# A change to a kernel

A Trainium2 kernel in raw Bass. Each change is traced through the code before it is run; then its result is given, and at the end why.

## The inputs

From the reference program:

~~~python
D_MODEL = 1024
BATCH = 1
SEQ = 512
DEPTH = 2
DEC_BATCH = 8
DEC_SEQ = 4
PAST_LEN = 4096
PAGE_SIZE = 128
MIX_WIDTH = D_MODEL
H_GLA = 4
DV_GLA = (MIX_WIDTH // 2) // H_GLA
DK_GLA = DV_GLA // 2
GATE_RANK = 16
GATE_TEMP = 16.0
H_RET = 4
DK_RET = (MIX_WIDTH // 2) // H_RET
DV_RET = DK_RET
D_FF = ((8 * D_MODEL // 3 + 127) // 128) * 128
CHUNK = 64
ROPE_BASE = 10000.0
EPS = 1e-6
PROJ_SIZES = (H_GLA * DK_GLA, H_GLA * DK_GLA, H_GLA * DV_GLA, H_GLA * DV_GLA, GATE_RANK,
              H_RET * DK_RET, H_RET * DK_RET, H_RET * DV_RET, H_RET * DV_RET)
PROJ_COLS = sum(PROJ_SIZES)
kernel_name = "hymba_gla_retnet_macaron_step"
_drawn_inputs = setup_inputs
def setup_inputs(seed: int = 0) -> dict:
    key = jax.random.key(seed)
    ks = jax.random.split(key, 16)
    f = jnp.float32
    nrm = lambda k, shape, s: jax.random.normal(k, shape, f) * s
    return {
        "x_prompt": nrm(ks[0], (BATCH, SEQ, D_MODEL), 1.0),
        "x_sample": nrm(ks[1], (DEC_BATCH, DEC_SEQ, D_MODEL), 1.0),
        "state_gla": nrm(ks[2], (DEPTH, DEC_BATCH, H_GLA, DK_GLA, DV_GLA), 2.0),
        "state_ret": nrm(ks[3], (DEPTH, DEC_BATCH, H_RET, DK_RET, DV_RET), 2.0),
        "norm_g": 1.0 + nrm(ks[4], (DEPTH, 6, D_MODEL), 0.05),
        "w1_gu": nrm(ks[5], (DEPTH, D_MODEL, 2 * D_FF), D_MODEL ** -0.5),
        "w1_down": nrm(ks[6], (DEPTH, D_FF, D_MODEL), D_FF ** -0.5),
        "w2_gu": nrm(ks[7], (DEPTH, D_MODEL, 2 * D_FF), D_MODEL ** -0.5),
        "w2_down": nrm(ks[8], (DEPTH, D_FF, D_MODEL), D_FF ** -0.5),
        "w_in": nrm(ks[9], (DEPTH, D_MODEL, PROJ_COLS), D_MODEL ** -0.5),
        "w_a2": nrm(ks[10], (DEPTH, GATE_RANK, H_GLA * DK_GLA), GATE_RANK ** -0.5),
        "b_a": nrm(ks[11], (DEPTH, H_GLA * DK_GLA), 0.1),
        "gn_gla": 1.0 + nrm(ks[12], (DEPTH, H_GLA * DV_GLA), 0.05),
        "gn_ret": 1.0 + nrm(ks[13], (DEPTH, H_RET * DV_RET), 0.05),
        "w_out": nrm(ks[14], (DEPTH, MIX_WIDTH, D_MODEL), MIX_WIDTH ** -0.5),
    }
def setup_inputs(seed=0):
    import zlib
    import numpy as np
    out = dict(_drawn_inputs(seed))
    spreads = {}
    factors = {}
    for name, (base, spread) in spreads.items():
        noise = np.random.default_rng([zlib.crc32(name.encode()), seed]).standard_normal(out[name].shape)
        drawn = base * np.exp(spread * noise) if base else spread * noise
        out[name] = __import__('jax').numpy.asarray(drawn.astype(out[name].dtype))
    for name, factor in factors.items():
        out[name] = (out[name] * factor).astype(out[name].dtype)
    return out
~~~

## The kernel

This version passes the check below. Parts that the changes do not touch are left out, as marked.

~~~python
from contextlib import ExitStack
import concourse.bass as bass
from concourse import mybir
F32 = mybir.dt.float32
F32R = mybir.dt.float32r
U8 = mybir.dt.uint8
ALU = mybir.AluOpType
ACT = mybir.ActivationFunctionType
AX = mybir.AxisListType
P = 128
EPS = 1e-6
LN_EXP = "natural_log_exp_and_others"
GATE_TEMP = 16.0
SPLIT_SLOTS = 4
UNITS = 4
UNIT_KT = 8
CH = 128
# ... lines 18 to 31 left out
def trunk_kernel(nc, x_prompt, x_sample, state_gla, state_ret, norm_g, w1_gu, w1_down, w2_gu, w2_down,
# ... lines 33 to 36 left out
    TP, D = x_prompt.shape[1:]
# ... lines 38 to 48 left out
    NCH = TP // CH
# ... lines 50 to 65 left out
    RET_K = RET_Q + HR * DKR
    RET_V = RET_K + HR * DKR
    RET_G = RET_V + HR * DV
    IN_GROUPS = (("qk_a", 0), ("q_r", RET_Q), ("k_r", RET_K), ("v_a", GLA_V), ("v_r", RET_V),
                 ("g_a", GLA_G), ("g_r", RET_G))
    NIN = 1 + UNITS * len(IN_GROUPS)
    UP_GROUPS, DOWN_GROUPS, OUT_GROUPS = KF // 2, KD, KD // UNITS
    UP = (0, UP_GROUPS + DOWN_GROUPS + len(IN_GROUPS) + OUT_GROUPS)
    DOWN = (UP[0] + UP_GROUPS, UP[1] + UP_GROUPS)
    WIN = DOWN[0] + DOWN_GROUPS
    WOUT = WIN + len(IN_GROUPS)
    GROUPS = DOWN[1] + DOWN_GROUPS
    NL = len(LEVELS)
    SCAN_SLOT = 5
    STEPS = ["q", "k"] + list(range(NL))
    STEP_SLOTS = [6, 8, 10, 12, 14, 15, 16, 17, 18, 19]
    DIFF_SLOT = dict(zip(STEP_SLOTS, STEPS))
    PROD_SLOT = dict(zip(STEP_SLOTS[1:], STEPS))
    SCORE_SLOT = {t + 1: s for t, s in PROD_SLOT.items() if s not in ("q", "k")}
    SCORE_SLOT.update({21: NL, 22: NL + 1})
    TAKE_SLOT = {t + 1: n for t, n in SCORE_SLOT.items()}
    DIAG_SLOT = STEP_SLOTS[-1] + 1
    ROT0 = 1 + UNITS
    V_LAST = 5 * UNITS
    G0 = V_LAST + 1
    S = NCH
    QUADS = P // TS
    KR, KG = HR * P, QT * P
    IN_ORDER = (1, 2, 3, 0) + tuple(range(4, NIN))
    IN_BANK = [6, 0, 2, 4] + [2 * (t % 2) for t in range(4, NIN)]
# ... lines 96 to 102 stand in the diff
    BACK_BANKS = ((2, 3), (5, 7), (1, 3), (5, 7), (1, 3))
    BACK_S_AT = 6
    DELTAS_BEHIND = {1: (0, 1), 2: (2, 3), 3: (4,), 4: (5, 6), 5: (7,)}
    UPDATE_ORDER = tuple(range(HG, HA)) + tuple(range(HG))
    with ExitStack() as ctx:
        def sb(name, shape, dt=F32):
            return ctx.enter_context(nc.sbuf_tensor(name, shape, dt))
        def sem(name):
            return ctx.enter_context(nc.semaphore(name))
        def sig(name, per_layer):
            return Signal(sem(name), per_layer)
        def overlay(*tensors):
            out = []
            with ExitStack() as place:
                for name, shape, dt in tensors:
                    out.append(place.enter_context(nc.sbuf_tensor(name, shape, dt)))
            return out
        x = sb("x", [P, KD, T])
        raw = sb("raw", [P, UNITS, UNIT_KT, P])
        w_hi = sb("w_hi", [P, SPLIT_SLOTS, UNIT_KT // 2, P], F32R)
        w_lo = sb("w_lo", [P, SPLIT_SLOTS, UNIT_KT // 2, P], F32R)
        cst = sb("cst", [P, consts.shape[1]])
        msk = sb("msk", [P, masks.shape[1]], U8)
        rstd_pre = sb("rstd_pre", [P, T])
        acc = sb("acc", [P, T])
        sq = sb("sq", [P, 2, T])
        tmp = sb("tmp", [P, 2, T])
        vecs = sb("vecs", [P, NV])
        chunk_decay = sb("chunk_decay", [P, QT, NCH + NS])
        s_gla = sb("s_gla", [P, 2, 2, QT, DV])
# ... lines 133 to 137 left out
        ret_state, gla_state, v_gla_s, v_split, k_split = overlay(
            ("ret_state", [P, HR, NS, DV], F32), ("gla_state", [P, QT, NS, DV], F32),
            ("v_gla_s", [TS, HG, P], F32), ("v_split", [P, HA, P], F32R),
            ("k_split", [P, HR * P + QT * P], F32R))
# ... lines 142 to 146 left out
        x_tok, vec_rows, mask_rows = overlay(("x_tok", [P, NCH + 1, D], F32), ("vec_rows", [P, P], F32),
                                             ("mask_rows", [P, masks.shape[1]], F32))
        y_tok, = overlay(("y_tok", [P, NCH + 1, D], F32))
        (qk_a, b_cum, e_buf, k_lvl, _, q_dec, k_dec, v_t, g_t, q_r, k_r, a_gla, a_gla_s, a_ret_s,
         w_a2_sb) = overlay(
# ... lines 152 to 158 left out
            ("a_gla", [P, 2, NCH, 2, CH], F32),
# ... lines 160 to 203 left out
        tables_loaded, masks_loaded, x_loaded = sem("tables_loaded"), sem("masks_loaded"), [sem(f"x_loaded{i}") for i in range(NCH)]
# ... lines 205 to 209 left out
        split_ready = [sem(f"split_ready{i}") for i in range(SPLIT_SLOTS)]
        split_used = [sem(f"split_used{i}") for i in range(SPLIT_SLOTS)]
# ... lines 212 to 237 left out
        NSTEP = NCH + 1
        turned, v_tok_ready, k_tok_ready = sig("turned", NSTEP + 1), sig("v_tok_ready", NCH), sig("k_tok_ready", NCH)
        qd_ready, q_zeroed, q_masked = sig("qd_ready", NCH - 1), sig("q_zeroed", 1), sig("q_masked", 1)
        ret_scores, a_ret_ready = sig("ret_scores", NSTEP), sig("a_ret_ready", NSTEP)
        state_delta, state_ready = sig("state_delta", NCH), sig("state_ready", NCH)
# ... lines 243 to 248 left out
        v_high, v_low = sig("v_high", 2), sig("v_low", 2)
        v_masked, s_delta, s_updated = sig("v_masked", HA), sig("s_delta", HA), sig("s_updated", HA)
# ... lines 251 to 260 left out
        def wait(eng, signal, l, i):
            eng.wait_ge(signal.sem, signal.at(l, i))
# ... lines 263 to 301 left out
        def _(sp):
            sp.dma_start(cst[:, 0:cc["cos"][0]], consts[:, 0:cc["cos"][0]]).then_inc(loaded, 16)
            for c_ in range(NCH // 2):
                sp.dma_start(x_tok[:, c_, :], x_prompt[0, c_ * P:(c_ + 1) * P, :]).then_inc(x_loaded[c_], 16)
            def unit(g, u, rows, kt):
                sp.wait_ge(split_ready[split_slot(u, 1)], 2 * g + (u // 2 + 1))
                sp.sem_inc(units_issued, 1)
# ... lines 309 to 318 left out
                with sp.Fori(0, DOWN_GROUPS) as m:
                    k_parts(l * GROUPS + DOWN[f] + m, w_down, l, bass.ds(m * P, P), DOWN_KT)
            with sp.Fori(0, DEPTH) as l:
                ffn(l, 0, w1_gu, w1_down)
                for j, (_, col) in enumerate(IN_GROUPS):
                    for u in range(UNITS):
                        unit(l * GROUPS + (WIN + j), u, w_in[l, :, col + u * P:col + (u + 1) * P], KD)
                for j in range(OUT_GROUPS):
                    for u in range(UNITS):
                        unit(l * GROUPS + (WOUT + j), u, w_out[l, :, j * (UNITS * P) + u * P:j * (UNITS * P) + (u + 1) * P], KD)
                    if j == 0:
                        sp.wait_ge(in_read.sem, l * NIN + NIN)
                        for h in range(HR):
                            sp.dma_start(ret_state[:, h, :, :], state_ret[l, :, h].rearrange("b k v -> k b v"))\
                                .then_inc(states_loaded, 16)
                        for q in range(QT):
                            sp.dma_start(gla_state[:, q, :, :], state_gla[l, :, 2 * q:2 * q + 2]
                                         .rearrange("b p k v -> (p k) b v")).then_inc(states_loaded, 16)
                ffn(l, 1, w2_gu, w2_down)
            y_rows = y_prompt[0].rearrange("(c p) d -> p c d", p=P)
            sp.wait_ge(y_copied, 4)
            sp.dma_start(y_rows[:, 0:2, :], y_tok[:, 0:2, :]).then_inc(stored, 16)
            sp.wait_ge(y_copied, 6)
            sp.dma_start(y_rows[:, 2:4, 0:W], y_tok[:, 2:4, 0:W]).then_inc(stored, 16)
            sp.wait_ge(y_copied_dve, 2)
            sp.dma_start(y_rows[:, 2:4, W:2 * W], y_tok[:, 2:4, W:2 * W]).then_inc(stored, 16)
            sp.wait_ge(y_copied, 7)
            sp.wait_ge(y_copied_dve, 3)
            sp.dma_start(y_sample.rearrange("b t d -> (b t) d"), y_tok[0:TS, NCH, :]).then_inc(stored, 16)
            sp.wait_ge(stored, 4 * 16)
# ... lines 349 to 359 stand in the diff
                    hi, lo = weight_place(u, half, k0, n, u in keep, own.get(u))
                    pool.wait_ge(hi_split, g * (2 * UNITS) + (i + 1))
                    pool.tensor_tensor(lo, raw[:, u, k0:k0 + n, :], hi.bitcast(F32), ALU.subtract)\
                        .then_inc(split_ready[split_slot(u, half)], 1)
            def spread_sample(l):
                wait(pool, in_read, l, NIN - 1)
                for n, src, dst in ((HA, v_t, v_spread), (HR, k_r, k_spread[:, 0:HR, :]), (QT, k_dec, k_spread[:, HR:HR + QT, :])):
                    o = pool.tensor_copy(dst.rearrange("p h (o t) -> p h o t", o=QUADS),
                                         src[:, :, TP:T].rearrange("p h (o t) -> p h o t", o=1).broadcast_to([P, n, QUADS, TS]))
                o.then_inc(rows_spread.sem, 1)
            def mask_queries(l):
                pool.wait_ge(tables_loaded, 16)
                wait(pool, o_ready, l, NCH - 2)
                pool.sem_inc(mask_begun, 1)
                pool.memset(acc[:, :], 0.0)
                pool.memset(v_tok[:, 0], 0.0).then_inc(q_zeroed.sem, 1)
                wait(pool, q_zeroed, l, 0)
                q_decay = c("q_decay").rearrange("p (h b t) -> p h b t", h=HR, b=1)[:, :, :, 0:DS]
                for n, src, dst in ((QT, q_dec, q_gla_s), (HR, q_r, q_ret_s)):
                    for b0, nb in ((0, NS - 1), (NS - 1, 1)):
                        t0, at, step_ = TP + b0 * DS, b0 * (TS + DS), (TS + DS if nb > 1 else DS)
                        scale = q_decay if n == HR else ones[:, 0:n * DS].rearrange("p (h b t) -> p h b t", h=n, b=1)
                        o = pool.tensor_tensor(
                            dst[:, :, at:at + nb * step_].rearrange("p h (b t) -> p h b t", b=nb)[:, :, :, 0:DS],
                            src[:, :, t0:t0 + nb * DS].rearrange("p h (b t) -> p h b t", b=nb),
                            scale.broadcast_to([P, n, nb, DS]), ALU.mult)
                o.then_inc(q_masked.sem, 1)
            for l in range(DEPTH):
                for f in range(2):
                    group(l * GROUPS + UP[f], FULL_KT, UNIT_ORDER if l or f else PAIR_ORDER, own=THIRD_OWN)
# ... lines 390 to 406 left out
        def _(pe):
            for s in range(SPLIT_SLOTS):
                pe.sem_inc(split_used[s], 1)
            def wait_split(g, u, half):
                pe.wait_ge(split_ready[split_slot(u, half)], 2 * g + (u // 2 + 3))
# ... lines 412 to 445 left out
            def turn_others():
                pe.wait_ge(sample_loaded, 16)
                pe.wait_ge(vec_ready, 1)
                for d in range(KD):
                    mm = pe.transpose(ps[:, 1, d * TS:(d + 1) * TS], x_tok[0:TS, NCH, d * P:(d + 1) * P], ident[0:TS, 0:TS])
                mm.then_inc(x_turned, 1)
                for c_ in range(NCH // 2, NCH):
                    pe.wait_ge(x_loaded[c_], 16)
# ... lines 454 to 482 left out
            def ffn(l, f):
# ... lines 484 to 486 left out
                elif l == 0:
                    keep_clock_up(WARM_UP, 2)
# ... lines 489 to 567 left out
            def level_scores(l, n):
# ... lines 569 to 574 left out
                for c_ in range(NCH):
# ... lines 576 to 582 left out
                if m < DS:
                    wait(pe, scores_taken, l, n - 1)
                    pe.sem_inc(sample_begun, 1)
# ... lines 586 to 591 left out
            def diagonal_scores(l, sample):
                wait(pe, diag_prod, l, 0)
                wait(pe, scores_taken, l, NL if sample else NL - 1)
                pe.sem_inc(sample_begun, 1)
# ... lines 596 to 601 left out
            def turn(l, c_):
# ... lines 603 to 607 left out
                elif c_ == 1:
                    wait(pe, o_normed, l, 0)
                elif c_ == 2:
# ... lines 611 to 622 left out
            def turn_sample(l, part):
                b0 = BANK0[S]
                if part == 0:
                    wait(pe, rows_spread, l, 0)
                    wait(pe, o_normed, l, NCH - 2)
                else:
                    wait(pe, o_gated, l, NCH - 3)
                for h in range(HG):
                    pe.transpose(ps[:, b0 + part, h * P:(h + 1) * P], v_spread[:, part * HG + h, :], ident)
                for i in range(QT if part else HR):
                    mm = pe.transpose(ps[:, b0 + 2 + part, i * P:(i + 1) * P], k_spread[:, part * HR + i, :], ident)
                mm.then_inc(turned.sem, 1)
            def scores(l, c_):
                t0, n, b0 = c_ * CH, (TS if c_ == S else CH), BANK0[c_]
                if c_ == S:
                    b0 = BANK0[NCH - 1] + 1
                    wait(pe, state_ready, l, NCH - 1)
# ... lines 640 to 646 left out
                if c_ == S:
# ... lines 648 to 679 left out
            def back(l, c_):
                n = TS if c_ == S else CH
# ... lines 682 to 685 left out
                elif c_ < S:
                    wait(pe, state_ready, l, c_)
                    if c_ == NCH - 1:
                        wait(pe, a_ret_ready, l, S)
# ... lines 690 to 696 left out
            def out_sample(l, heads):
                if heads[0] == 0:
                    wait(pe, q_masked, l, 0)
                    pe.wait_ge(states_loaded, l * STATE_LOADS + STATE_LOADS)
                    pe.sem_inc(sample_begun, 1)
                    wait(pe, v_low, l, 0)
                    wait(pe, k_decayed, l, 0)
                if heads[0] == HG:
                    wait(pe, v_low, l, 1)
                    wait(pe, a_ret_ready, l, S)
                def place(h):
                    a, i = out_slot(h)
                    return ps[0:TS, BANK0[S] + 2 * a, i * DV:(i + 1) * DV]
                for h in heads:
                    pe.matmul(place(h), a_gla_s[:, h % 2, h // 2, :] if h < HG else a_ret_s[:, h - HG, :],
                              v_gla_s[:, h, :] if h < HG else v_ret_s[:, h - HG, :], start=True, stop=False)
                for b in range(NS):
                    for h in heads:
                        if h < HG:
                            rows = slice(h % 2 * DKG, (h % 2 + 1) * DKG)
                            queries, state = q_gla_s[rows, h // 2, b * TS:(b + 1) * TS], gla_state[rows, h // 2, b, :]
                        else:
                            queries, state = q_ret_s[:, h - HG, b * TS:(b + 1) * TS], ret_state[:, h - HG, b, :]
                        mm = pe.matmul(place(h), queries, state, start=False, stop=(b == NS - 1))
                if heads[-1] == HA - 1:
                    mm.then_inc(o_ready.sem, 1)
            def sample_delta(l, i):
                h = UPDATE_ORDER[i]
                wait(pe, v_masked, l, i)
                if i == 0:
                    wait(pe, k_low, l, 0)
                if i >= 2:
                    wait(pe, s_updated, l, i - 2)
                else:
                    wait(pe, o_gated, l, S - 1)
                tile = HR + h // 2 if h < HG else h - HG
                keys = k_split[:, tile * P:(tile + 1) * P]
                for a in range(2):
                    mm = pe.matmul(ps[:, 2 * (i % 2) + a, :], keys,
                                   v_by_batch(i)[:, a * NS // 2:(a + 1) * NS // 2, :], start=True, stop=True)
                mm.then_inc(s_delta.sem, 1)
            def step(l, kind, c_):
                if kind == "turn":
                    turn(l, c_)
                elif kind == "scores":
                    scores(l, c_)
                else:
                    out(l, c_)
            def mixing_tail(l):
                back(l, 1)
                turn(l, 2)
                turn(l, 3)
                scores(l, 2)
                out(l, 2)
                scores(l, 3)
                out(l, 3, range(0, 2))
# ... lines 753 to 763 stand in the diff
                g = l * GROUPS + WOUT
                for half, k0, n in half_units(KD):
                    for j in range(2):
                        wait_split(g, j, half)
                    for k in range(n):
                        if k0 + k == BACK_S_AT:
                            back(l, S)
                        wait(pe, ol_ready, l, k0 + k)
                        for j in range(2):
                            s = split_slot(j, half)
                            products(w_hi[:, s, k, :], w_lo[:, s, k, :], o_hi, o_lo, k0 + k, 4 + 2 * j, k0 + k == 0,
                                     k0 + k == KD - 1, parts=(0,))
                for j in range(2):
                    for half, k0, n in half_units(KD):
                        s = split_slot(j, half)
                        for k in range(n):
                            wait(pe, ol_ready, l, 2 * HA + k0 + k)
                            mm = products(w_hi[:, s, k, :], w_lo[:, s, k, :], o_hi, o_lo, k0 + k, 4 + 2 * j, k0 + k == 0,
                                          k0 + k == KD - 1, parts=(1,))
                        mm.then_inc(split_used[s], 1)
            def out_projection(l):
                first_out_pair(l)
                for m in range(1, KD - 2):
                    if m > 1:
                        wait(pe, y_read, l, Y_AT[1] + m - 2)
                        unit(l * GROUPS + (WOUT + m // UNITS), m % UNITS, KD, o_hi, o_lo, 0, 4 + 2 * (m % 2), True, True)
                    for i in DELTAS_BEHIND[m]:
                        sample_delta(l, i)
                last_out_tiles(l)
            def last_out_tiles(l):
                g = l * GROUPS + (WOUT + OUT_GROUPS - 1)
                def slots_free(u):
                    for half in range(2):
                        pe.sem_inc(split_used[split_slot(u, half)], 1)
# ... lines 798 to 823 left out
            for c_ in range(NCH // 2):
                pe.wait_ge(x_loaded[c_], 16)
# ... lines 826 to 871 left out
        def _(act):
            def pre_high(l, q, a, k):
                wait_x(act, l, q, a, k)
                act.activation(xs_hi[:, k, TOK[a]], x[:, k, TOK[a]], ACT.Copy, scale=gain(l, 2 * q, k))\
                    .then_inc(xh_ready.sem, 1)
            def pre_square(l, q, j):
                act.activation(x_sq[:, 2 * j:2 * j + 2, :], x[:, 2 * j:2 * j + 2, :], ACT.Square).then_inc(xsq_ready.sem, 1)
            def root(dst, src, i, log_sig, ready_sig, l):
                act.activation(dst, src, ACT.Ln, bias=eps, scale=1.0 / D).then_inc(log_sig.sem, 1)
                wait(act, log_sig, l, i)
                act.activation(dst, dst, ACT.Exp, scale=-0.5).then_inc(ready_sig.sem, 1)
            def post_root(l, q, a):
                wait(act, post_sum, l, 2 * q + a)
                root(acc[:, TOK[a]], bank_part(4, a), 2 * q + a, post_log, post_ready, l)
            def split_high(g, u, kts, halves_of=(0, 1), keep=False, own=None):
                for half in halves_of:
                    if half == 0:
                        act.wait_ge(raw_ready[u], g * 16 + 16)
                    _, k0, n = half_units(kts[u])[half]
                    if not keep and own is None:
                        act.wait_ge(split_used[split_slot(u, half)], 2 * g + (u // 2 + 1))
                    hi, _ = weight_place(u, half, k0, n, keep, own)
                    act.activation(hi, raw[:, u, k0:k0 + n, :], ACT.Copy).then_inc(hi_split, 1)
            def split_in(l, t):
                if t < NIN:
                    split_high(l * GROUPS + (WIN + (t - 1) // UNITS), (t - 1) % UNITS, FULL_KT)
                else:
                    split_high(l * GROUPS + WOUT, t - NIN, FULL_KT)
            def first_group(l, q):
                return l * GROUPS + (UP[0], WIN, UP[1])[q]
# ... lines 902 to 911 stand in the diff
                if (l, q) in STATS_BEHIND:
                    post_root(*STATS_BEHIND[l, q], 1)
                if q != 2:
                    split_high(g, 2, FULL_KT, own=w_third)
                for k in range(KD):
                    pre_high(l, q, 1, k)
                    if k % 4 == 3:
                        pre_square(l, q, k // 2 - 1)
                        pre_square(l, q, k // 2)
                split_high(g, 3, FULL_KT)
                if q != 1:
                    split_high(g + 1, 0, FULL_KT)
                if q == 0:
                    act.dma_start(a_raw[:, :, :], w_in[l, :, A_LO:A_LO + GR].rearrange("(k p) m -> p k m", p=P))\
                        .then_inc(a_loaded, 16)
                elif q == 1:
                    for i in range(2):
                        act.dma_start(w_a2_sb[i * GR:(i + 1) * GR, :], w_a2[l]).then_inc(w_a2_loaded, 16)
                wait(act, pre_sum, l, q)
                for cols, place in STATS_PLACE:
                    o = act.activation(rstd_pre[:, cols], place, ACT.Ln, bias=eps, scale=1.0 / D)
                o.then_inc(pre_log.sem, 1)
                wait(act, pre_log, l, q)
                act.activation(rstd_pre[:, :], rstd_pre[:, :], ACT.Exp, scale=-0.5).then_inc(pre_ready.sem, 1)
            def up_pair(l, f, i, next_kts, units=((0, 1), (2, 3))):
                for par in range(2):
                    at = l * gate_scaled.per + i * 2 + (f * KF + par + 1)
                    act.wait_ge(gate_scaled.sem, at)
                    act.activation(tmp[:, 0, :], tmp[:, 0, :], ACT.Silu).then_inc(gate_silu.sem, 1)
                    act.wait_ge(h_prod.sem, at)
# ... lines 942 to 956 left out
            def split_before(l, q, g0, m):
# ... lines 958 to 960 left out
                elif m + 2 == KD - 1:
                    split_high(g0 + (m + 2) // UNITS, (m + 2) % UNITS, FULL_KT, (0,), own=w_fourth)
            def split_behind(l, q, g0, m):
# ... lines 964 to 967 left out
                elif m + 2 < KD - 1:
                    split_high(g0 + (m + 2) // UNITS, (m + 2) % UNITS, FULL_KT, own=w_third if m + 2 == KD - 2 else None)
                elif m + 2 < KD:
# ... lines 971 to 978 left out
            def post_norm(l, q, g0, last_unit, after_tile=None):
# ... lines 980 to 991 left out
                if q == 1:
# ... lines 993 to 1003 left out
                    for k in range(AHEAD_OF_6):
                        pre_high(l, 2, 0, k)
# ... lines 1006 to 1015 left out
                if not last:
                    for k in range(KD // 2):
                        pre_high(l + q // 2, (q + 1) % 3, 0, k)
# ... lines 1019 to 1032 left out
            def act_step(l, kind, c_):
                n, b0 = TS if c_ == S else CH, BANK0[c_]
                if kind == "turn":
                    wait(act, turned, l, c_)
                    if c_:
                        wait(act, state_delta, l, c_ - 1)
                    if c_ >= 2:
                        wait(act, o_ready, l, c_ - 2)
                    for i in range(2):
                        act.activation(v_tok[:, c_ % 2, 4 * i:4 * i + 4, :],
                                       ps[:, b0 + i, :].rearrange("p (h v) -> p h v", v=DV), ACT.Copy)
                    act.activation(k_tok[:, KR:KR + KG], ps[:, b0 + 3, 0:KG], ACT.Copy).then_inc(v_tok_ready.sem, 1)
                elif kind == "squares":
                    wait(act, o_ready, l, c_)
                    for a in range(2):
                        o = act.activation(sq[0:n, a, 0:4 * DV], ps[0:n, b0 + 2 * a, :], ACT.Square)
                    o.then_inc(o_sq.sem, 1)
                elif kind == "root":
                    if c_ < 2:
                        act.preload_act_table_set(LN_EXP)
                    wait(act, o_ms, l, c_)
                    act.activation(rms[0:n, 1, :], rms[0:n, 0, :], ACT.Ln, bias=eps[0:n], scale=1.0 / DV)\
                        .then_inc(o_log.sem, 1)
                    wait(act, o_log, l, c_)
                    act.activation(rms[0:n, 0, :], rms[0:n, 1, :], ACT.Exp, scale=-0.5).then_inc(o_root.sem, 1)
                    if c_ < 2:
                        act.preload_act_table(ACT.Silu)
# ... lines 1060 to 1065 left out
            def take_sample(l, part):
                wait(act, turned, l, S + part)
                bank = ps[:, BANK0[S] + part, :].rearrange("p (h v) -> p h v", v=DV)
                act.activation((v_gla_s, v_ret_s)[part][:, :, :], bank[0:TS], ACT.Copy)
                act.activation(v_split[:, HG * part:HG * part + HG, :], bank, ACT.Copy).then_inc(v_high.sem, 1)
            def take_sample_keys(l):
                act.activation(k_split[:, KR:KR + KG], ps[:, BANK0[S] + 3, 0:KG], ACT.Copy)
                wait(act, k_decayed, l, 0)
                act.activation(k_split[:, 0:KR], tmp[:, 0, 0:KR], ACT.Copy).then_inc(k_high.sem, 1)
            def store_prompt_states(l):
                last = NCH - 1
# ... lines 1077 to 1082 left out
            def high_outputs(l, part):
                if part == 0:
                    wait(act, first_gated, l, 0)
                wait(act, o_gated, l, (0, NCH - 2, S - 1)[part])
# ... lines 1087 to 1092 left out
            def store_sample_state(l, i):
# ... lines 1094 to 1098 left out
                elif h % 2:
# ... lines 1100 to 1108 left out
            act.dma_start(x_tok[0:TS, NCH, :], x_sample.rearrange("b t d -> (b t) d")).then_inc(sample_loaded, 16)
# ... lines 1110 to 1116 left out
            for c_ in range(NCH // 2, NCH):
                act.wait_ge(x_loaded[c_ - NCH // 2], 16)
                act.dma_start(x_tok[:, c_, :], x_prompt[0, c_ * P:(c_ + 1) * P, :]).then_inc(x_loaded[c_], 16)
            for l in range(DEPTH):
# ... lines 1121 to 1135 left out
                for t in range(SCAN_SLOT, NIN):
                    if t == NIN - 1:
                        act_step(l, "squares", 1)
                        act_step(l, "root", 1)
                        copy_first(l)
                    split_in(l, t + 2)
                    if ROT0 <= t < ROT0 + 2 * HR:
                        swap_halves(l, t)
                    if t in DIFF_SLOT:
                        s = DIFF_SLOT[t]
                        if s == "q":
                            wait(act, b_ready, l, 0)
                            act.activation(e_buf[:, :, :], b_cum[:, :, :], ACT.Exp, scale=1.0 / GATE_TEMP)\
                                .then_inc(exp_ready.sem, 1)
                        else:
                            n = 0 if s == "k" else 1 + s
                            wait(act, diff_ready, l, n)
                            act.activation(e_buf[:, :, :], e_buf[:, :, :], ACT.Exp, scale=1.0 / GATE_TEMP)\
                                .then_inc(exp_ready.sem, 1)
                    if t == G0 - 1:
                        act.preload_act_table(ACT.Silu)
                    if t >= G0:
                        wait(act, in_read, l, t)
                        act.activation(g_t[:, t - G0, :], g_t[:, t - G0, :], ACT.Silu).then_inc(silu_done.sem, 1)
                    if t in IN_SLOT_STEPS:
                        kind, c_ = IN_SLOT_STEPS[t]
                        for part in HALF_STEPS.get(kind, (kind,)):
                            act_step(l, part, c_)
                act_step(l, "turn", 2)
                act.preload_act_table_set(LN_EXP)
                act_step(l, "turn", 3)
                act_step(l, "squares", 2)
# ... lines 1168 to 1175 stand in the diff
                high_outputs(l, 1)
                act_step(l, "squares", S)
                act_step(l, "root", S)
                high_outputs(l, 2)
                post_norm(l, 1, l * GROUPS + WOUT, out_unit, after_tile=store_behind)
                pre_norm(l, 2, AHEAD_OF_6)
                up(l, 1)
                post_norm(l, 2, l * GROUPS + DOWN[1], down_unit)
            for n, (chunks, half) in enumerate(((range(0, 2), 0), (range(0, 2), 1), (range(2, 4), 0))):
                act.wait_ge(y_turned, n + 1)
                for c_ in chunks:
                    act.activation(y_tok[:, c_, half * W:(half + 1) * W], ps[:, 2 * c_ + half, :], ACT.Copy)\
                        .then_inc(y_copied, 1)
            act.wait_ge(y_turned, 5)
            act.activation(y_tok[0:TS, NCH, 0:W], ps[0:TS, 0, :], ACT.Copy).then_inc(y_copied, 1)
            act.wait_ge(states_stored, DEPTH * STATE_DMAS)
        @block.vector
        def _(dve):
            def pre_low(l, q, a, k):
                wait(dve, xh_ready, l, (2 * q + a) * KD + k)
                dve.scalar_tensor_tensor(out=xs_lo[:, k, TOK[a]], in0=x[:, k, TOK[a]], scalar=gain(l, 2 * q, k),
                                         in1=xs_hi[:, k, TOK[a]].bitcast(F32), op0=ALU.mult, op1=ALU.subtract)\
                   .then_inc(xs_ready.sem, 1)
            def add_x_squares(l, q):
                for n, (to, frm, size, ready, step) in enumerate(((0, 2, 2, 1, None), (4, 6, 2, 3, None), (0, 4, 2, None, 1),
                                                                  (0, 1, 1, None, 2))):
                    if ready is not None:
                        wait(dve, xsq_ready, l, q * KP + ready)
                    if step is not None:
                        wait(dve, xsq_step, l, q * KP + step)
# ... lines 1206 to 1304 left out
            def products(l, s):
# ... lines 1306 to 1308 left out
                if s == "q":
                    dve.tensor_copy(chunk_decay[:, :, 0:NCH], e_buf[:, :, CH - 1:TP:CH])
                    dve.tensor_copy(chunk_decay[:, :, NCH:NCH + NS], e_buf[:, :, TP + DS - 1:T:DS])
                    dve.tensor_tensor(q_dec[:, :, :], queries, e_buf[:, :, :], ALU.mult).then_inc(prod_ready.sem, 1)
                elif s == "k":
# ... lines 1314 to 1325 left out
            def take_scores(l, n):
# ... lines 1327 to 1330 left out
                for p in range(2):
                    if n < NL:
# ... lines 1333 to 1335 left out
                        o = dve.copy_predicated(
                            a_gla[:, p].rearrange("p c x (n h m) -> p (c x) n h m", h=2, m=m)[:, :, :, 1, :],
                            mask.rearrange("p (x n m) -> p x n m", x=1, m=m).broadcast_to([P, 2 * NCH, nb, m]),
                            ps[:, 4 + 2 * (n % 2) + p, :].rearrange("p (x n m) -> p x n m", x=2 * NCH, m=m))
# ... lines 1340 to 1347 left out
                    elif n == NL:
                        mask = msk[:, NL * (CH // 2):NL * (CH // 2) + CH].rearrange("p (x t) -> p x t", x=1)
                        for hh in range(QT):
                            o = dve.copy_predicated(a_gla[:, p, :, hh, :], mask.broadcast_to([P, NCH, CH]),
# ... lines 1352 to 1357 left out
            def turn_keys(l, c_):
                wait(dve, turned, l, c_)
                if 0 < c_ < S:
                    wait(dve, state_delta, l, c_ - 1)
                kt, decay = (tmp[:, 0, 0:KR], c("k_decay_s")) if c_ == S else (k_tok[:, 0:KR], c("k_decay"))
# ... lines 1363 to 1365 left out
                o.then_inc((k_decayed if c_ == S else k_tok_ready).sem, 1)
            def low_values(l, part):
                wait(dve, v_high, l, part)
                low, heads = slice(P // 2, P), slice(HG * part, HG * part + HG)
                dve.tensor_tensor(v_split[low, heads, :], ps[low, BANK0[S] + part, :].rearrange("p (h v) -> p h v", v=DV),
                                  v_split[low, heads, :].bitcast(F32), ALU.subtract).then_inc(v_low.sem, 1)
            def low_keys(l):
                wait(dve, k_high, l, 0)
                for at in (TS, 3 * TS):
                    low = slice(at, at + TS)
                    dve.tensor_tensor(k_split[low, 0:KR], tmp[low, 0, 0:KR], k_split[low, 0:KR].bitcast(F32), ALU.subtract)
                    o = dve.tensor_tensor(k_split[low, KR:KR + KG], ps[low, BANK0[S] + 3, 0:KG],
                                          k_split[low, KR:KR + KG].bitcast(F32), ALU.subtract)
                o.then_inc(k_low.sem, 1)
            def decay_scores(l, c_):
                t0 = c_ * CH
                wait(dve, ret_scores, l, c_)
                if c_ == S:
                    dve.tensor_tensor(a_ret_s.rearrange("p h t -> p (h t)"), ps[0:TS, BANK0[NCH - 1] + 1, 0:HR * TS],
# ... lines 1385 to 1390 left out
                if 0 < c_ < S:
# ... lines 1392 to 1419 left out
            def sum_squares(l, c_):
                n = TS if c_ == S else CH
# ... lines 1422 to 1426 left out
            def norm_outputs(l, c_):
                n = TS if c_ == S else CH
                wait(dve, o_root, l, c_)
                if c_:
                    wait(dve, o_turned, l, c_ - 1)
                for a in range(2):
                    o = dve.tensor_tensor(o_tok[0:n, 4 * a:4 * a + 4, :],
                                          ps[0:n, BANK0[c_] + 2 * a, :].rearrange("p (h v) -> p h v", v=DV),
                                          rms[0:n, 0, 4 * a:4 * a + 4].rearrange("p (h v) -> p h v", v=1)
                                          .broadcast_to([n, 4, DV]), ALU.mult)
                o.then_inc(o_normed.sem, 1)
            def gate_outputs(l, c_):
                t0, n = c_ * CH, TS if c_ == S else CH
                wait(dve, silu_done, l, HA - 1)
                if c_ == 0:
                    wait(dve, first_copied, l, 0)
                    for a in range(2):
                        v = v_t[:, 4 * a:4 * a + 4, 0:CH]
                        o = dve.tensor_tensor(v, v, g_t[:, 4 * a:4 * a + 4, 0:CH], ALU.mult)
                    o.then_inc(first_gated.sem, 1)
                    return
                wait(dve, o_turned, l, c_)
                for a in range(2):
                    o = dve.tensor_tensor(v_t[:, 4 * a:4 * a + 4, t0:t0 + n],
                                          ps[:, BACK_BANKS[c_][a], 0:4 * n].rearrange("p (h t) -> p h t", t=n),
                                          g_t[:, 4 * a:4 * a + 4, t0:t0 + n], ALU.mult)
                o.then_inc(o_gated.sem, 1)
            def low_outputs(l, part):
                for h in range(HA):
                    wait(dve, oh_ready, l, part * HA + h)
                    dve.scalar_tensor_tensor(out=o_lo[:, h, CONV[part]], in0=v_t[:, h, CONV[part]], scalar=head_gain(l, h),
                                             in1=o_hi[:, h, CONV[part]].bitcast(F32), op0=ALU.mult, op1=ALU.subtract)\
                       .then_inc(ol_ready.sem, 1)
            def mask_values(l, i):
                h = UPDATE_ORDER[i]
                if i >= 2:
                    wait(dve, s_delta, l, i - 2)
                dve.tensor_tensor(v_by_batch(i), v_split[:, h:h + 1, :].bitcast(F32).broadcast_to([P, NS, DV]),
                                  c("batch_mask").rearrange("p (b x) -> p b x", x=1).broadcast_to([P, NS, DV]),
                                  ALU.mult).then_inc(v_masked.sem, 1)
            def update_sample_state(l, i):
                h = UPDATE_ORDER[i]
                wait(dve, s_delta, l, i)
                delta = ps[:, 2 * (i % 2):2 * (i % 2) + 2, :]
                if h < HG:
                    rows, q = slice(h % 2 * DKG, (h % 2 + 1) * DKG), h // 2
                    for b in range(NS):
                        o = dve.scalar_tensor_tensor(out=gla_state[rows, q, b, :], in0=gla_state[rows, q, b, :],
                                                     scalar=chunk_decay[rows, q, NCH + b:NCH + b + 1],
                                                     in1=delta[rows, b // 4, b % 4 * DV:(b % 4 + 1) * DV],
                                                     op0=ALU.mult, op1=ALU.add)
                else:
                    s = ret_state[:, h - HG, :, :].rearrange("p (a b) v -> p a (b v)", a=2)
                    o = dve.scalar_tensor_tensor(out=s, in0=s, scalar=gammas[h - HG] ** DS, in1=delta, op0=ALU.mult,
                                                 op1=ALU.add)
                o.then_inc(s_updated.sem, 1)
            def dve_step(l, kind, c_):
                if kind == "turn":
                    turn_keys(l, c_)
                elif kind == "scores":
                    decay_scores(l, c_)
                elif kind == "state":
                    update_states(l, c_)
                elif kind == "squares":
                    sum_squares(l, c_)
                elif kind == "root":
                    norm_outputs(l, c_)
                else:
                    gate_outputs(l, c_)
            dve.wait_ge(loaded, LOADS)
# ... lines 1497 to 1524 left out
            for l in range(DEPTH):
# ... lines 1526 to 1529 left out
                for t in IN_ORDER:
# ... lines 1531 to 1535 left out
                    if t == NIN - 2:
                        dve_step(l, "scores", 1)
                        dve_step(l, "state", 1)
                    if t == NIN - 1:
                        dve_step(l, "squares", 1)
                        dve_step(l, "root", 1)
# ... lines 1542 to 1550 left out
                    if t == SCAN_SLOT:
                        wait(dve, z_ln, l, 0)
                        wait(dve, z_min, l, 0)
                        dve.tensor_tensor(k_lvl[:, :, :], k_lvl[:, :, :], e_buf[:, :, :], ALU.subtract)\
                           .then_inc(log_gate.sem, 1)
                        wait(dve, log_gate, l, 0)
                        for q in range(QT):
                            o = dve.tensor_tensor_scan(b_cum[:, q, :], c("scan_keep"), k_lvl[:, q, :], 0.0, ALU.mult, ALU.add)
                        o.then_inc(b_ready.sem, 1)
                    if ROT0 < t <= ROT0 + 2 * HR:
                        rotate(l, t - 1 - ROT0)
                    if t in PROD_SLOT:
                        products(l, PROD_SLOT[t])
                    if t in DIFF_SLOT:
                        exponents(l, DIFF_SLOT[t])
                    if t == DIAG_SLOT:
                        wait(dve, prod_ready, l, NL + 1)
                        dve.tensor_tensor(e_buf[:, :, :], qk_a[:, 0:QT, :], qk_a[:, QT:2 * QT, :], ALU.mult)\
                           .then_inc(diag_prod.sem, 1)
                    if t in IN_SLOT_STEPS:
                        kind, c_ = IN_SLOT_STEPS[t]
                        for part in HALF_STEPS.get(kind, (kind,)):
                            dve_step(l, part, c_)
                dve_step(l, "back", 1)
                dve_step(l, "turn", 2)
                dve_step(l, "scores", 2)
                dve_step(l, "state", 2)
                dve_step(l, "turn", 3)
                dve_step(l, "back", 0)
                dve_step(l, "scores", 3)
                dve_step(l, "squares", 2)
# ... lines 1582 to 1593 stand in the diff
                mask_values(l, 0)
                low_outputs(l, 1)
                dve_step(l, "squares", S)
                dve_step(l, "root", S)
                dve_step(l, "back", S)
                low_outputs(l, 2)
                mask_values(l, 1)
                for i in range(2):
                    update_sample_state(l, i)
                    mask_values(l, i + 2)
                for m in range(KD):
                    add_squares(l, 1, m)
                    for i in DELTAS_BEHIND.get(m, ()) if m > 1 else ():
                        update_sample_state(l, i)
                        if i + 2 < HA:
                            mask_values(l, i + 2)
                residual(l, 1, pre=(l, 2))
                up(l, 1)
                for m in range(KD):
                    add_squares(l, 2, m)
                residual(l, 2, pre=(l + 1, 0) if l + 1 < DEPTH else None)
            dve.wait_ge(y_turned, 4)
            for c_ in range(NCH // 2, NCH):
                dve.tensor_copy(y_tok[:, c_, W:2 * W], ps[:, 2 * c_ + 1, :]).then_inc(y_copied_dve, 1)
            dve.wait_ge(y_turned, 5)
            dve.tensor_copy(y_tok[0:TS, NCH, W:2 * W], ps[0:TS, 2, :]).then_inc(y_copied_dve, 1)
_INS = ["x_prompt", "x_sample", "state_gla", "state_ret", "norm_g", "w1_gu", "w1_down", "w2_gu", "w2_down",
        "w_in", "w_a2", "b_a", "gn_gla", "gn_ret", "w_out"]
PAST_LEN = 4096
ROPE_BASE = 10000.0
# ... lines 1624 to 1661 left out
    return tab, np.concatenate(parts, 1).astype(np.float32), [float(g) for g in gam]
def kernel(**inputs):
# ... lines 1664 to 1672 left out
    B, TP, D = given["x_prompt"].shape
# ... lines 1674 to 1685 left out
~~~

## The check

Each version is built for the chip and then run in the instruction-level simulator with its race detector on. The run must end, and the outputs must be finite and agree with the reference within bounds. A version can fail by a data race, a semaphore race, a deadlock, NaN or inf, wrong values, a read of memory that it has not written, or a refusal by the build. The simulator fills memory that was never written with NaN and refuses most reads of bytes that still belong to an earlier tile. The race detector takes semaphore waits and drains, with what follows from them, as order. Queue order serves between TensorE's matmuls and transposes, except in the row-tile case below; on another engine it does not order a compute instruction's write after an earlier compute instruction's read, whatever the distance. It also counts as data races, when nothing orders them, two engines on one PSUM bank and 32-partition quadrant, reads included; two matmuls from different row tiles of one tiling mode into one bank and quadrant; and two Pool instructions in which different Q7 cores both read or both write the same 16 partitions, the cores being counted from each operand's start partition. A wait on an engine's compute instruction covers its earlier compute instructions. Most reads of SBUF or PSUM bytes last written under another tensor's name are refused, padding included.

## Change 1, to the kernel above

~~~diff
--- before.py
+++ after.py
@@ -96,7 +96,7 @@
     IN_SLOT_STEPS = {23: ("turn", 0), 24: ("scores", 0), 25: ("out", 0), 26: ("turn", 1)}
     HALF_STEPS = {"out": ("squares", "root"), "scores": ("scores", "state")}
     TURN_BANKS = ((4, 5, 6, 7), (5, 6, 7, 3))
-    WARM_UP, AHEAD_OF_6 = 4, 4
+    WARM_UP, AHEAD_OF_6 = 7, 4
     STATS_AT, SUMS_AT = (2, 2, 4), 3
     assert NCH == 4
     BANK0 = (4, 4, 0, 4, 0)
@@ -349,11 +349,8 @@
         @block.gpsimd
         def _(pool):
             for s in range(SPLIT_SLOTS):
-                pool.sem_inc(split_ready[s], 1)
+                pool.sem_inc(split_ready[s], 2)
             pool.wait_ge(loaded, LOADS)
-            pool.wait_ge(x_loaded[NCH // 2 - 1], 16)
-            for s in range(SPLIT_SLOTS):
-                pool.sem_inc(split_ready[s], 1)
             def group(g, kts, order=UNIT_ORDER, keep=(), own={}):
                 for i, (u, half) in enumerate(order):
                     _, k0, n = half_units(kts[u])[half]
@@ -753,11 +750,11 @@
                 turn_sample(l, 0)
                 back(l, 2)
                 out(l, 3, range(2, HR))
-                turn_sample(l, 1)
                 scores(l, S)
                 out_sample(l, (0, 1))
+                turn_sample(l, 1)
+                out_sample(l, (2, 3))
                 back(l, 3)
-                out_sample(l, (2, 3))
                 for h in range(HG, HA):
                     out_sample(l, (h,))
             def first_out_pair(l):
@@ -902,10 +899,10 @@
             def pre_norm(l, q, first=0):
                 g = first_group(l, q)
                 for k in range(first, KD):
-                    if l == 0 and q == 0 and k % 4 == 0:
+                    pre_high(l, q, 0, k)
+                    if l == 0 and q == 0 and k % 4 == 3:
                         for u in range(2):
                             split_high(g, u, FULL_KT, (k // 4,))
-                    pre_high(l, q, 0, k)
                 if l == 0 and q == 0:
                     act.dma_start(cst[:, cc["cos"][0]:], consts[:, cc["cos"][0]:]).then_inc(tables_loaded, 16)
                     act.dma_start(mask_rows[:, :], masks).then_inc(masks_loaded, 16)
@@ -1168,8 +1165,8 @@
                 act_step(l, "root", 2)
                 take_sample(l, 0)
                 act_step(l, "squares", 3)
+                act_step(l, "root", 3)
                 take_sample(l, 1)
-                act_step(l, "root", 3)
                 take_sample_keys(l)
                 store_prompt_states(l)
                 high_outputs(l, 0)
@@ -1582,12 +1579,12 @@
                 dve_step(l, "root", 2)
                 dve_step(l, "state", 3)
                 low_values(l, 0)
+                dve_step(l, "turn", S)
                 dve_step(l, "back", 2)
-                dve_step(l, "turn", S)
                 dve_step(l, "squares", 3)
                 dve_step(l, "scores", S)
+                dve_step(l, "root", 3)
                 low_values(l, 1)
-                dve_step(l, "root", 3)
                 low_keys(l)
                 dve_step(l, "back", 3)
                 low_outputs(l, 0)
~~~

### Trace

1. Hunks in order.
 - `WARM_UP` goes from 4 to 7; it is passed to `keep_clock_up(WARM_UP, 2)`.
 - Pool raises each `split_ready` by 2 at once and drops its wait on `x_loaded[1]`.
 - PE tail: `turn_sample(l, 1)` (banks 1, 3) moves behind `scores(l, S)` and `out_sample(0, 1)`; `out_sample(2, 3)` (banks 0, 2) moves ahead of `back(l, 3)` (banks 5, 7).
 - ACT `pre_norm`: the first weight splits follow `pre_high` k=3 and k=7 instead of preceding k=0 and k=4.
 - ACT tail: root 3 goes ahead of `take_sample(l, 1)`.
 - DVE tail: turn S goes ahead of back 2, root 3 ahead of `low_values(l, 1)`.

2. Warm-up. The body of `keep_clock_up` is left out, so what 7 changes beyond an argument cannot be read. No printed semaphore carries a count derived from it.

3. `split_ready`. The initial total stays 2. SP waits for `2 * g + (u // 2 + 1)`: at g=0, u=0 needs 1 and u=2 needs 2, both now met at once. Could that DMA hit bytes in use? `raw[:, u]` is a separate tensor with four places, all fresh at g=0. At g=1, u=0 needs 3, which is 2 plus Pool's first split of that slot; u=2 needs 4. The last group follows the same formula. PE's first need is 3, again a real split. Only Pool increments these semaphores, in program order, so no wait can be met by a rival increment.

4. Did `x_loaded[1]` protect a Pool write? Pool's first work waits `hi_split`. Units 0 and 1 go to `w_hi`/`w_lo`, separate tensors. Unit 2 may use an `own` place whose address is left out, but ACT splits it after all `pre_high` calls, and Pool follows ACT through `hi_split`. The table wait `loaded` stays.

5. `pre_norm` order. ACT now emits halves 0 of u=0,1 after k=3 and halves 1 after k=7, the same `hi_split` order as before. `pre_high` waits on x through `wait_x` and on no weight split, so no cycle arises. `split_used` starts at 1 and g=0, u=0 needs 1.

6. PE tail, first sample outputs. `out_sample((0, 1))` writes banks 0 and 2, which `turn_sample(l, 0)` filled. Readers are `take_sample(0)` and `low_values(0)` on bank 0, and DVE turn S on bank 2. `wait(pe, v_low, l, 0)` and `wait(pe, k_decayed, l, 0)` cover all three. Chunk 2's readers of those banks are covered by `o_normed` NCH-2 in `turn_sample(l, 0)`.

7. `scores(l, S)` has lost the earlier `o_gated` wait of `turn_sample(l, 1)`. It writes bank 4+1=5, and the `o_gated` item concerned is back 2, in banks 1 and 3. Its own wait on `state_ready` 3 covers DVE's chunk 3 score and state reads. `back(l, 3)` reuses bank 5 only after `a_ret_ready` S.

8. `turn_sample(l, 1)` writes banks 1 and 3 after `o_gated` index 1, which is chunk 2 since chunk 0 returns through `first_gated`. `turned` is still raised S, then S+1. `out_sample((2, 3))` has no wait of its own but stays in banks 0 and 2, already cleared by step 6, while ACT and DVE read banks 1 and 3. Each head's group is closed before the next pair starts.

9. Is there a cycle? DVE: low 0 needs `take_sample(0)`; turn S needs `turned` S; back 2 needs PE back 2; squares 3 needs ACT squares 3; scores S needs PE scores S; root 3 needs ACT root 3, which needs DVE squares 3. PE scores S and `out_sample(0, 1)` need state 3, low 0, turn S and Pool's masks, all earlier or independent. `turn_sample(1)` needs back 2. Only then does ACT take part 1 and DVE run low 1. PE back 3 needs root 3 and `a_ret_ready` S, neither behind low 1. Heads 4 onward need low 1. The chain closes without a loop.

10. DVE write after read. Turn S writes `tmp[:, 0]` earlier. The dropped predecessor wait was `o_turned` 2, reached through PE back 2 with `state_ready` 2 and `o_normed` 2; `turned` S already follows `o_normed` 2, whose DVE instruction comes after state 2. Back 2 itself touches `v_t`, `g_t` and PSUM. Is `o_tok` safe at root 3? `norm_outputs` waits `o_turned` 2.

11. `rms` and `sq`. ACT squares S comes after `high_outputs(l, 1)` with `o_gated` index 2, so chunk 3's norm has read `rms` before sum S writes it. `sum_squares(3)` is behind `o_sq` 3, and PE's last out(3) follows the `o_normed` 2 wait. `take_sample_keys` still follows both `turned` S+1 and `k_decayed`.

12. Weighing. No printed line yields a fault. The riskiest access is `out_sample((0, 1))` writing banks 0 and 2 ahead of `turn_sample(l, 1)`; the `v_low` and `k_decayed` waits close it. Remaining doubt lies in left-out bodies such as `keep_clock_up` and the overlay addresses. The forecast is a pass.

Verdict before the run: it passes the check (chance of passing: 84 in 100).

### Result

The version failed with a data race.

~~~text
RaceCondition: Single-core race (core 0)
READ(v_split) without proper synchronization with prior op WRITE(v_split) which is DVE instruction #351, but this READ is only synchronized with DVE instructions through #350.
Prior Instruction I-14676 : DVE TensorTensor wait:S[v_high]>=2 out=[dt.float32r@v_split_set+66048:[[1024, 64], [1, 512]]] in=[dt.float32@ps_set+262656:[[4096, 64], [1, 512]], dt.float32@v_split_set+66048:[[1024, 64], [1, 512]]] op=AluOpType.subtract  update:S[v_low]++1
Current Instruction I-14702 : DVE TensorTensor out=[dt.float32r@v_rows_set+1024:[[2048, 128], [1, 1024]]] in=[dt.float32@v_split_set+512:[[1024, 128], [0, 8], [1, 128]], dt.float32@cst_set+3049:[[3057, 128], [1, 8], [0, 128]]] op=AluOpType.mult  update:S[v_masked]++1
~~~

## Trying a fix

The message names two DVE instructions. The prior one, #351, waits `v_high` >= 2: it is `low_values(l, 1)` at l=0, writing rows 64 up, heads 4 to 7 of `v_split` (66048 = 64 * 1024 + 512). The current one is `mask_values(l, 0)`: `UPDATE_ORDER[0]` is `HG` = 4, hence +512. DVE is ordered only through #350. Before, `low_values(l, 1)` preceded root 3, so `o_normed` 3, PE `back(l, 3)` and the `o_turned` 3 wait of back 3 covered it. The change's DVE swap puts root 3 first, so that path ends before #351; `low_keys` waits `k_high`, which follows no `v_low`. The repair needs a completion wait between write and read. `v_low` 1 in `mask_values` at i == 0 keeps the new order; undoing the swap would not. Later heads are covered too.

~~~diff
--- before.py
+++ after.py
@@ -1457,4 +1457,6 @@
             def mask_values(l, i):
                 h = UPDATE_ORDER[i]
+                if i == 0:
+                    wait(dve, v_low, l, 1)
                 if i >= 2:
                     wait(dve, s_delta, l, i - 2)
~~~

`v_low` is raised only by the two `low_values` calls of a layer, both earlier on DVE, so the wait on index 1 orders the read after the write and cannot deadlock. No count or space changes. `low_keys` comes after that increment and stays uncovered, but `mask_values` does not read `k_split`. What remains is a second fault behind this one, in the moved sample outputs or in left-out bodies; the printed waits on banks 0 to 3 appear to hold. Chance of passing: 85 in 100.

The patched version passed the check.

The run confirms that the added wait cures the fault: it names the write's own increment, keeps every hunk of change 1, and no second fault shows. It adds no order beyond what that read needs. The older path through PE `back(l, 3)` is likely rather than shown, since that body is partly left out. The try's words that `k_high` "follows no `v_low`" are too broad: it follows index 0, through PE `out_sample((0, 1))`, `turn_sample(l, 1)` and ACT's wait on `turned`. It does not follow index 1, the one that matters here. No run tested a hunk alone, and the patched version was not run on a chip.

## Why change 1 failed

The check takes semaphore waits and drains, with what follows from them, as order, and the message shows that a read after a write on DVE needs such order too. `mask_values` waits only under `if i >= 2:`, so its first call borrowed order. Before the change it likely came through the signal of root 3, which then followed the write.

On a chip harm is unlikely (not run). The Trainium skill's VectorE page calls same-engine read-after-write unsafe, but measured that one intervening DVE op removes the stale read. `low_keys`, back 3 and `low_outputs(l, 0)` all intervene.

The trace in hindsight. Steps 9 to 11 left out the deciding question. Step 9 traced "Only then does ACT take part 1 and DVE run low 1" solely for a cycle. Step 10 asked about a DVE write after a read for turn S and `o_tok`, and step 11 about `rms` and `sq`. None asked who reads `v_split` after the moved `low_values(l, 1)`, or which wait had covered that write. Queue order on DVE was left standing as if enough.

The printed code gave the warning: `mask_values` has no wait for i = 0, and `UPDATE_ORDER` starts at `HG`, a head of part 1. The DVE waits between the two calls are on `k_high`, `silu_done`, `o_turned` and `oh_ready`. None of them could be shown from printed lines to follow the moved write. Step 12's "No printed line yields a fault" and its forecast of a pass were wrong; it ranked a PSUM access as riskiest. Step 4 was also false in a detail without bearing on this fault: ACT splits unit 2 after the `pre_high(l, q, 0, k)` loop but before the `pre_high(l, q, 1, k)` loop, so not after all `pre_high` calls.

To carry over. When two instructions on one engine swap places, list every later access that conflicts with the now later one, on the same engine too unless it is TensorE, whose queue order serves except across row tiles. Check that some wait or drain still orders each of them after it; the signal of the other instruction may have done so before.
